# A change to a kernel

A Trainium2 kernel in raw Bass. Each change is traced through the code before it is run; then its result is given, and at the end why.

## The inputs

From the reference program:

~~~python
D_MODEL = 1024
BATCH = 1
SEQ = 1024
DEPTH = 1
N_META = 16
BLK = 128
WINDOW = 128
ROPE_THETA = 10000.0
EPS = 1e-6
NEG_INF = -1e30
SWA_HQ = 8
SWA_HKV = 2
SWA_G = SWA_HQ // SWA_HKV
SWA_DH = 64
DIFF_H = 8
DIFF_DQ = 32
DIFF_DV = 2 * DIFF_DQ
IN_WIDTHS = (SWA_HQ * SWA_DH, SWA_HKV * SWA_DH, SWA_HKV * SWA_DH,
             DIFF_H * 2 * DIFF_DQ, DIFF_H * 2 * DIFF_DQ, DIFF_H * DIFF_DV)
IN_WIDTH = 2304
MIX_WIDTH = SWA_HQ * SWA_DH + DIFF_H * DIFF_DV
N_EXPERTS = 32
TOP_K = 4
D_FF = D_MODEL
SWIGLU_LIMIT = 7.0
SWIGLU_ALPHA = 1.702
MOE_BLK = 128
kernel_name = "hymba_swa_sink_diffattn_gptoss_moe"
_drawn_inputs = setup_inputs
def setup_inputs(seed: int = 0) -> dict:
    key = jax.random.key(seed)
    ks = jax.random.split(key, 24)
    f32 = jnp.float32
    def nrm(k, shape, s):
        return jax.random.normal(k, shape, f32) * s
    def gain(k, shape):
        return 1.0 + 0.05 * jax.random.normal(k, shape, f32)
    return {
        "x": nrm(ks[0], (BATCH, SEQ, D_MODEL), 1.0),
        "meta_tokens": nrm(ks[1], (N_META, D_MODEL), 1.0),
        "g_attn": gain(ks[2], (DEPTH, D_MODEL)),
        "w_in": nrm(ks[3], (DEPTH, D_MODEL, IN_WIDTH), D_MODEL ** -0.5),
        "g_q_swa": gain(ks[4], (DEPTH, SWA_DH)),
        "g_k_swa": gain(ks[5], (DEPTH, SWA_DH)),
        "g_q_diff": gain(ks[6], (DEPTH, DIFF_DQ)),
        "g_k_diff": gain(ks[7], (DEPTH, DIFF_DQ)),
        "sink_swa": nrm(ks[8], (DEPTH, SWA_HQ), 0.5),
        "lambda_q1": nrm(ks[9], (DEPTH, DIFF_DQ), 0.1),
        "lambda_k1": nrm(ks[10], (DEPTH, DIFF_DQ), 0.1),
        "lambda_q2": nrm(ks[11], (DEPTH, DIFF_DQ), 0.1),
        "lambda_k2": nrm(ks[12], (DEPTH, DIFF_DQ), 0.1),
        "g_diff_head": gain(ks[13], (DEPTH, DIFF_DV)),
        "w_out": nrm(ks[14], (DEPTH, MIX_WIDTH, D_MODEL), MIX_WIDTH ** -0.5),
        "g_ffn": gain(ks[15], (DEPTH, D_MODEL)),
        "w_router": nrm(ks[16], (DEPTH, D_MODEL, N_EXPERTS), D_MODEL ** -0.5),
        "b_router": nrm(ks[17], (DEPTH, N_EXPERTS), 0.01),
        "w_mlp1": nrm(ks[18], (DEPTH, N_EXPERTS, D_MODEL, 2 * D_FF), D_MODEL ** -0.5),
        "b_mlp1": nrm(ks[19], (DEPTH, N_EXPERTS, 2 * D_FF), 0.02),
        "w_mlp2": nrm(ks[20], (DEPTH, N_EXPERTS, D_FF, D_MODEL), D_FF ** -0.5),
        "b_mlp2": nrm(ks[21], (DEPTH, N_EXPERTS, D_MODEL), 0.02),
    }
def setup_inputs(seed=0):
    import zlib
    import numpy as np
    out = dict(_drawn_inputs(seed))
    spreads = {}
    factors = {'g_q_swa': 5.522,
     'g_k_swa': 3.717,
     'sink_swa': 8.0,
     'lambda_q2': 3.492,
     'b_mlp1': 5.73,
     'b_mlp2': 6.584}
    for name, (base, spread) in spreads.items():
        noise = np.random.default_rng([zlib.crc32(name.encode()), seed]).standard_normal(out[name].shape)
        drawn = base * np.exp(spread * noise) if base else spread * noise
        out[name] = __import__('jax').numpy.asarray(drawn.astype(out[name].dtype))
    for name, factor in factors.items():
        out[name] = (out[name] * factor).astype(out[name].dtype)
    return out
~~~

## The kernel

This version passes the check below. Parts that the changes do not touch are left out, as marked.

~~~python
import math
from contextlib import ExitStack
import numpy as np
import concourse.bass as bass
from concourse import mybir
F32 = mybir.dt.float32
F32R = mybir.dt.float32r
I32 = mybir.dt.int32
U32 = mybir.dt.uint32
ALU = mybir.AluOpType
ACT = mybir.ActivationFunctionType
AX = mybir.AxisListType
P = 128
D = 1024
KC = D // P
SEQ = 1024
NT = SEQ // P
N_META = 16
# ... lines 19 to 23 left out
HD, DQ, DV = 8, 32, 64
# ... lines 25 to 28 left out
N_EXP, TOP_K = 32, 4
LIMIT, ALPHA = 7.0, 1.702
GLU_LIMIT = LIMIT / (1.0 + math.exp(-ALPHA * LIMIT))
CAP = SEQ
JOB = 2 * P
FEW = P // 2
MAX_JOBS = N_EXP + SEQ * TOP_K // JOB - 1
NJ = 64
# ... lines 37 to 39 left out
    def step(ins):
        n[0] += 1
        ins.then_inc(sem, 1)
        eng.wait_ge(sem, n[0])
# ... lines 44 to 47 left out
def project(nc, a, v_all, qk_dram):
    with ExitStack() as ctx:
        sb = lambda n, s, d=F32: ctx.enter_context(nc.sbuf_tensor(n, s, d))
        used = []
        def sem(n):
            used.append(nc.alloc_semaphore(n + "_in"))
            return used[-1]
        T = NT + 1
        RAW, RING, GW = 4, 13, 512
# ... lines 57 to 60 left out
        rows = [P] * NT + [N_META]
# ... lines 62 to 69 left out
        wlo = sb("w_in_lo", [P, RING, GW], F32R)
# ... lines 71 to 78 left out
        ident = sb("ident1", [P, P])
# ... lines 80 to 87 left out
        ss = sb("ss1", [P, T])
        rs = sb("rs1", [P, T])
# ... lines 90 to 99 left out
        ss_done, std_done, rs_done, u_done = sem("ss_done"), sem("std_done"), sem("rs_done"), sem("u_done")
# ... lines 101 to 437 left out
C_ID, C_TRI, C_EXP, C_BASE, C_JOB, C_STEP, C_W = 0, 128, 256, 288, 320, 384, 388
class FirstPieces:
    SLOTS = 4
    def __init__(self, nc, ctx):
        self.raw = ctx.enter_context(nc.sbuf_tensor("raw_first", [P, self.SLOTS, 2048], F32, side="right"))
        self.landed = [ctx.enter_context(nc.semaphore(f"w_landed{i}")) for i in range(self.SLOTS)]
    def w_out(self):
        return self.raw[:, :, :].rearrange("p s (k n) -> p (s k) n", n=D)
    def load(self, sp, a):
        w1 = a["w_mlp1"][0, 0].rearrange("(h k p) n -> h p k n", h=2, p=P)
        for k in range(self.SLOTS):
# ... lines 449 to 461 stand in the diff
        sb = lambda n, s, d=F32: ctx.enter_context(nc.sbuf_tensor(n, s, d, side="right"))
        self.nc = nc
        self.first = first
        self.w_sb = first.w_out()
# ... lines 466 to 468 left out
        self.gf = sb("g_ffn_sb", [P, D])
        self.cst = sb("cst", [P, C_W])
        self.ones = sb("ones", [P, P])
        self.landed = ctx.enter_context(nc.semaphore("route_landed"))
    def load(self, sp, a):
        landed = self.landed
        sp.dma_start(self.cst[:, :], a["consts"][:, :]).then_inc(landed, 16)
# ... lines 476 to 484 left out
class DiffStacks:
    def __init__(self, nc, ctx):
        sb = lambda n, s, d=F32: ctx.enter_context(nc.sbuf_tensor(n, s, d))
        sem = lambda n: ctx.enter_context(nc.semaphore(n))
        self.q_st = sb("q_st", [P, 2, 2, SEQ], F32R)
        self.k_st = sb("k_st", [P, 2, 2, KEYS], F32R)
        self.ident = sb("ident2", [P, P])
# ... lines 492 to 498 left out
    def load_head(self, sp, qk_dram, h):
        for j in range(4):
            rows = slice(32 * j, 32 * j + 32)
# ... lines 502 to 504 left out
def attend_diff(nc, a, v_all, mixed, qk_dram, stacks, weights):
    with ExitStack() as ctx:
        sb = lambda n, s, d=F32: ctx.enter_context(nc.sbuf_tensor(n, s, d))
        sem = lambda n: ctx.enter_context(nc.semaphore(n))
        ps = lambda n, s: ctx.enter_context(nc.psum_tensor(n, s, F32))
        q_st, k_st, ident, lam = stacks.q_st, stacks.k_st, stacks.ident, stacks.lam
# ... lines 511 to 524 left out
        t_ps = ps("t_ps", [P, 2, 512])
        x_ps = ps("x_ps", [P, 512])
        o_ps = ps("o_ps", [P, 512])
# ... lines 528 to 757 left out
def attend_window(nc, a, v_all, mixed, qk_dram, stacks):
    with ExitStack() as ctx:
        sb = lambda n, s, d=F32: ctx.enter_context(nc.sbuf_tensor(n, s, d))
        sem = lambda n: ctx.enter_context(nc.semaphore(n))
        ps = lambda n, s: ctx.enter_context(nc.psum_tensor(n, s, F32))
# ... lines 763 to 770 left out
        ident = sb("ident3", [P, P])
# ... lines 772 to 777 left out
        t_ps = ps("ta_ps", [P, 2, 512])
        o_ps = ps("oa_ps", [P, 512])
# ... lines 780 to 792 left out
        which = [0 if t == 0 else 2 if t == NT - 1 else 1 for t in range(NT)]
        nchunk = [len(bands[u // HKV]) + 1 for u in range(U)]
        before = [sum(nchunk[:u]) for u in range(U + 1)]
# ... lines 796 to 924 left out
        def _(act):
            for n in range(U + 2):
# ... lines 927 to 929 left out
                if n < U:
# ... lines 931 to 934 left out
                    for j in range(G):
                        act.activation(sm[:, b, j, 0:w], sm[:, b, j, 0:w], ACT.Exp, bias=nm[:, b, j:j + 1],
                                       accum_out=ls[:, b, j:j + 1]).then_inc(exp_done, 1)
                    act.wait_ge(sink_in, n + 1)
                    act.activation(xs[:, b, :], xs[:, b, :], ACT.Exp).then_inc(sink_exp, 1)
                if n >= 2:
                    u = n - 2
                    act.wait_ge(o_ready, u + 1)
# ... lines 943 to 949 stand in the diff
        ps = lambda n, s: ctx.enter_context(nc.psum_tensor(n, s, F32))
        w_sb, wr, br, gd, gf = weights.w_sb, weights.wr, weights.br, weights.gd, weights.gf
        cst, ones, landed = weights.cst, weights.ones, weights.landed
# ... lines 953 to 956 left out
        wo_hi = sb("w_out_hi", [P, KC, D], F32R)
# ... lines 958 to 964 stand in the diff
        rs = sb("rs4", [P, NT])
# ... lines 966 to 977 left out
        none = sb("none", [P, JOB, 2], U32)
        gsum = sb("gsum", [P, NT])
        ec = sb("ec", [N_EXP, 8])
# ... lines 981 to 991 stand in the diff
        hs_done, hstd_done, head_done = sem("hs4_done"), sem("hstd4_done"), sem("head_done")
        wo_high, wo_low = sem("w_out_high"), sem("w_out_low")
        tm_ready, mt_high, mt_low = sem("tm_ready"), sem("mt_high"), sem("mt_low")
        o_ready, h2_done = sem("o4_ready"), sem("h2_done")
        ss_done, std_done, v_done = sem("ss4_done"), sem("std4_done"), sem("v_done")
        tv_ready, vt_done = sem("tv_ready"), sem("vt_done")
# ... lines 998 to 1004 stand in the diff
        NL = RouteWeights.LOADS
        def piece(i):
# ... lines 1007 to 1012 stand in the diff
                if t >= 2:
                    sp.wait_ge(h2_done, 2 * (t - 1))
                sp.dma_start(xs[:, t % 2, :], a["x"][0, t * P:(t + 1) * P, :]).then_inc(x_sem[t % 2], 16)
            load_x(0)
# ... lines 1017 to 1026 stand in the diff
                    sp.wait_ge(wo_high, 8)
                    sp.wait_ge(wo_low, 8)
# ... lines 1029 to 1039 stand in the diff
            pool.wait_ge(ready, 2)
            pool.dma_start(slot_dram.rearrange("(p n) c -> p (n c)", p=P), none[:, :, :].rearrange("p n c -> p (n c)")
# ... lines 1042 to 1044 left out
            for t in range(NT):
                pool.wait_ge(dst_done, t + 1)
                for k in range(TOP_K):
# ... lines 1048 to 1054 stand in the diff
            def head_std(t):
                act.wait_ge(hs_done, t + 1)
                act.activation(hr[:, :], hs[:, :], ACT.Sqrt, bias=eps[:, 1:2], scale=1.0 / DV).then_inc(hstd_done, 1)
            def copy_mt(t):
                act.wait_ge(tm_ready, t + 1)
                if t >= 2:
                    act.wait_ge(o_ready, 2 * (t - 1))
                act.copy(mt_hi[:, t % 2, :, :], turned()).then_inc(mt_high, 1)
# ... lines 1063 to 1068 stand in the diff
            head_std(0)
            copy_mt(0)
# ... lines 1071 to 1086 stand in the diff
                    act.wait_ge(h2_done, 2 * (t + 1))
# ... lines 1088 to 1100 stand in the diff
        @block.vector
        def _(dve):
# ... lines 1103 to 1109 left out
            def heads(t):
# ... lines 1111 to 1115 left out
                dve.tensor_reduce(hs[:, :], hsq[:, :].rearrange("p (h d) -> p h d", d=DV), AX.X, ALU.add).then_inc(hs_done, 1)
# ... lines 1117 to 1119 left out
                dve.tensor_tensor(v, v, gd[:, :].unsqueeze(1).broadcast_to((P, HD, DV)), ALU.mult).then_inc(head_done, 1)
            def copy_mt(t):
                dve.wait_ge(mt_high, t + 1)
                dve.tensor_tensor(mt_lo[:, t % 2, :, :], turned(), mt_hi[:, t % 2, :, :].bitcast(F32), ALU.subtract
                                  ).then_inc(mt_low, 1)
            def low_w(i):
                k, n = piece(i)
                dve.wait_ge(wo_high, i + 1)
# ... lines 1128 to 1143 stand in the diff
                step(dve.tensor_tensor(lg[:, :], r_ps[:, 0:N_EXP], br[:, :], ALU.add))
                step(dve.max(top[:, u, :], lg[:, :]))
                dve.tensor_tensor(gates[:, u, :], top[:, u, 0:TOP_K], top[:, u, 0:1].broadcast_to((P, TOP_K)), ALU.subtract
# ... lines 1147 to 1152 left out
                dve.tensor_reduce(sel[:, :], chosen[:, :, :].rearrange("p k e -> p e k"), AX.X, ALU.add).then_inc(sel_done, 1)
            def place(u):
# ... lines 1155 to 1160 left out
                for k in range(TOP_K):
                    step(dve.tensor_tensor_reduce(junk[:, :], chosen[:, k, :], pos[:, :], 1.0, 0.0, ALU.mult, ALU.add,
                                                  dst[:, u, k:k + 1]))
                step(dve.tensor_tensor(acc[:, :], acc[:, :], sel[:, :], ALU.add))
# ... lines 1165 to 1172 stand in the diff
            copy_mt(0)
            for i in range(4, 8):
# ... lines 1175 to 1184 stand in the diff
                    heads(t + 2)
# ... lines 1186 to 1194 stand in the diff
            dve.wait_ge(cnt_ready, 1)
            step(dve.tensor_copy(ec[:, 2:3], r_ps[0:N_EXP, 64:65]))
            step(dve.tensor_scalar(ej[:, 0, 0:4], cst[0:N_EXP, C_STEP:C_STEP + 4], ec[:, 2:3], None, ALU.is_lt))
            dve.tensor_reduce(ec[:, 1:2], ej[:, 0, 0:4], AX.X, ALU.add).then_inc(jobs_step, 1)
# ... lines 1199 to 1201 left out
            step(dve.tensor_tensor(ec[:, 3:4], ec[:, 4:5], ec[:, 1:2], ALU.add))
# ... lines 1203 to 1208 stand in the diff
            step(dve.scalar_tensor_tensor(out=jf[0:1, 4, :], in0=jf[0:1, 3, :], scalar=-float(JOB), in1=jf[0:1, 2, :],
                                          op0=ALU.mult, op1=ALU.add))
# ... lines 1211 to 1216 left out
            step(dve.scalar_tensor_tensor(out=jf[0:1, 4, :], in0=jf[0:1, 0, :], scalar=float(CAP), in1=jf[0:1, 3, :],
                                          op0=ALU.mult, op1=ALU.add))
            step(dve.tensor_copy(jobs[0:1, 0, :], jf[0:1, 0, :]))
# ... lines 1220 to 1225 stand in the diff
            pe.wait_ge(landed, 16 * NL)
            pe.wait_ge(ones_set, 1)
            def transpose_mixed(t):
# ... lines 1229 to 1234 stand in the diff
            def project_out(t, b, k0, k1):
                if b == 0:
                    pe.wait_ge(mt_low, t + 1)
                    if t >= 2:
                        pe.wait_ge(h2_done, 2 * (t - 1))
                for k in range(k0, k1):
                    if t == 0:
                        pe.wait_ge(wo_low, KC // 2 * b + k // 2 + 1)
                    out, n = o_ps[:, 2 * (t % 2) + b, :], slice(512 * b, 512 * b + 512)
                    pe.matmul(out, mt_hi[:, t % 2, k, :], wo_hi[:, k, n], start=(k == 0), stop=False)
                    pe.matmul(out, mt_hi[:, t % 2, k, :], wo_lo[:, k, n], start=False, stop=False)
                    ins = pe.matmul(out, mt_lo[:, t % 2, k, :], wo_hi[:, k, n], start=False, stop=(k == KC - 1))
                if k1 == KC:
# ... lines 1248 to 1258 stand in the diff
                if t >= 1:
                    pe.wait_ge(dst_done, t)
                for k in range(KC):
                    ins = pe.matmul(r_ps[:, 0:N_EXP], vt[:, k, :], wr[:, k, :], start=(k == 0), stop=(k == KC - 1))
                ins.then_inc(r_ready, 1)
            def ranks(t):
# ... lines 1265 to 1290 stand in the diff
                      ).then_inc(cnt_ready, 1)
            pe.wait_ge(jobs_step, 2)
# ... lines 1293 to 1299 stand in the diff
        ps = lambda n, s: ctx.enter_context(nc.psum_tensor(n, s, F32))
        NP = 12
        RAW, SPL, AHEAD, OWN = 6, 4, 3, 3
        PK = KC // 2
# ... lines 1304 to 1310 stand in the diff
        ht_lo = sb("ht_lo", [P, 2, KC, P], F32R)
        sg = sb("sg", [P, 2, 512])
        lin = sb("lin", [P, 2, 512])
        low = sb("low_rows", [FEW, 512])
        gf = sb("g_few", [FEW, 512])
# ... lines 1316 to 1328 stand in the diff
        G, LIN = 0, 1
        w_landed = [*first.landed, *[sem(f"w_landed{i}") for i in range(first.SLOTS, RAW)]]
# ... lines 1331 to 1337 stand in the diff
        half0_ready = sem("half0_ready")
        g_in, g_out, l_in, l_out, y_out = pair("g_read"), pair("gated"), pair("l_read"), pair("clamped"), pair("y_read")
        h_ready = pair("h_ready")
        t_ready, t_hi, t_lo = pair("t_ready"), pair("t_hi"), pair("t_lo")
# ... lines 1342 to 1354 stand in the diff
        L = bass.ds
        def job_value(eng, row, j, top):
            return eng.value_load(jobs[0:1, row, L(j, 1)], min_val=0, max_val=top)
        def job_count(eng):
            return eng.value_load(jobs[0:1, 3, 0:1], min_val=1, max_val=MAX_JOBS)
        def turn(eng, op, j, *args):
# ... lines 1361 to 1363 left out
            with eng.Else():
                with eng.If(both < 2):
# ... lines 1366 to 1374 stand in the diff
        def await_bank(eng, j, k, half, kind):
            if half == 0 and kind != "one":
                eng.wait_ge(half0_ready, j * len(DONE) + (DONE.index(k) + 2))
            else:
                eng.wait_ge(w_used, j * NP + (SPL + k + 1))
        @block.sync
        def _(sp):
            def load(k, e):
# ... lines 1383 to 1388 left out
                else:
                    src = w2[L(e, 1), kk - 8, :, :, :].rearrange("o p k n -> (o p) k n")
# ... lines 1391 to 1397 stand in the diff
                load(k, e0)
# ... lines 1399 to 1412 left out
            for half in range(2):
                sp.wait_ge(y_stored[half], n * 16)
            sp.sem_inc(passed, 1)
        @block.gpsimd
        def _(pool):
            def load_idx(j):
                base = job_value(pool, 1, j, N_EXP * CAP - JOB)
                src = slot_dram[L(base, JOB), :].rearrange("(h p) c -> p h c", p=P)
                pool.dma_start(idn[:, :, :], src).then_inc(idx_landed, 16)
            def gather(half):
                pool.indirect_dma_start(out=xg[:, half, :], out_offset=None, in_=v_dram[:, :],
                                        in_offset=bass.IndirectOffsetOnAxis(ap=idn[:, half, 0:1], axis=0),
                                        bounds_check=SEQ - 1, oob_is_err=False).then_inc(x_landed[half], 16)
# ... lines 1426 to 1446 stand in the diff
            pool.wait_ge(idx_landed, 16)
            pool.wait_ge(x0_ready, 1)
            gather(0)
            n = job_count(pool)
            with pool.Fori(0, n) as j:
# ... lines 1452 to 1454 left out
                pool.wait_ge(idx_kept, j * 2 + 2)
                pool.sem_inc(passed, 1)
                keep(idm, idn, idx_held)
                for half in range(2):
                    pool.wait_ge(x_landed[half], j * 16 + 32)
                pool.wait_ge(idx_held, j * 2 + 2)
                pool.sem_inc(passed, 1)
                load_idx(j + 2)
                pool.wait_ge(idx_landed, j * 16 + 32)
# ... lines 1464 to 1469 left out
                for half in range(2):
                    pool.wait_ge(y_out[half], j + 2)
                    pool.sem_inc(passed, 1)
                    pool.indirect_dma_start(out=sums[:, :],
                                            out_offset=bass.IndirectOffsetOnAxis(ap=idc[:, half, 0:1], axis=0),
                                            in_=ys[:, half, :], in_offset=None, bounds_check=SEQ - 1,
                                            oob_is_err=False, compute_op=ALU.add).then_inc(y_stored[half], 16)
                for half in range(2):
                    pool.wait_ge(y_stored[half], j * 16 + 16)
                pool.sem_inc(passed, 1)
                keep(idc, idm, idx_kept)
            pool.wait_ge(x_landed[0], n * 16 + 32)
            pool.wait_ge(x_landed[1], n * 16 + 16)
            pool.wait_ge(idx_landed, n * 16 + 16)
            pool.sem_inc(passed, 1)
        @block.scalar
        def _(act):
            act.preload_act_table(ACT.Gelu_apprx_sigmoid)
            act.sem_inc(g_out[0], 1)
            act.sem_inc(g_out[1], 1)
            act.sem_inc(y_out[0], 1)
            act.sem_inc(y_out[1], 1)
            act.sem_inc(t_hi[1], 1)
            act.sem_inc(x1_hi, 1)
            def split(j, k):
                act.wait_ge(w_landed[k % RAW], j * 32 + 16 * (k // RAW + 1))
                act.wait_ge(w_used, j * NP + (k + 1))
                act.copy(whi[:, k % SPL, :], raw(k)).then_inc(hi_done, 1)
            def glu(j, c, half, kind):
                m = FEW if half and kind == "few" else P
                act.wait_ge(g_in[half], j * 2 + (c + 2))
                act.activation(sg[0:m, half, :], sg[0:m, half, :], ACT.Gelu_apprx_sigmoid).then_inc(g_out[half], 1)
            def low_glu(j, c):
                await_bank(act, j, 4 * c + 1, 1, "few")
                act.wait_ge(gf_in, j * 6 + (2 * c + 1))
                act.copy(low[:, :], gl_ps[FEW:P, G, 1, :]).then_inc(low_in, 1)
            def low_lin(j, c):
                await_bank(act, j, 4 * c + 3, 1, "few")
                act.wait_ge(gf_in, j * 6 + (2 * c + 2))
                act.copy(low[:, :], gl_ps[FEW:P, LIN, 1, :]).then_inc(low_in, 1)
# ... lines 1510 to 1535 left out
            def body(j, kind):
# ... lines 1537 to 1551 left out
                for k in range(NP):
# ... lines 1553 to 1565 left out
                    if k == 8:
                        if kind != "one":
                            keep_x0(j + 1)
                        for half in halves:
# ... lines 1570 to 1582 stand in the diff
            with act.Fori(0, n) as j:
                turn(act, body, j)
        @block.vector
        def _(dve):
# ... lines 1587 to 1666 left out
            def body(j, kind):
# ... lines 1668 to 1684 left out
                for k in range(NP):
# ... lines 1686 to 1707 left out
                        keep_x0(j + 1)
# ... lines 1709 to 1724 stand in the diff
        @block.tensor
        def _(pe):
            pe.sem_inc(w_used, SPL)
            for s in (*t_ready, x1_ready, half0_ready):
                pe.sem_inc(s, 1)
            def transpose_x0(j):
                pe.wait_ge(x_landed[0], j * 16 + 16)
# ... lines 1732 to 1734 left out
            def transpose_x1(j, kind):
                pe.wait_ge(x_landed[1], j * 16 + 16)
# ... lines 1737 to 1761 left out
            def first(j, k, half, few):
# ... lines 1763 to 1790 left out
            def body(j, kind):
# ... lines 1792 to 1812 left out
                for k in range(2, NP):
# ... lines 1814 to 1830 left out
                    if k == 7 and kind != "one":
# ... lines 1832 to 1852 stand in the diff
def build(nc, a, out):
    dram = lambda n, s, d=F32: nc.dram_tensor(n, s, d, kind="Internal").ap()
    qk_dram = dram("qk_dram", [2, R_W, KEYS])
    v_dram = dram("v_dram", [SEQ, D])
    sums = out[0, :, :]
    slot_dram = dram("slot_dram", [N_EXP * CAP, 2], U32)
    with nc.sbuf_tensor("gates", [P, NT, TOP_K], F32) as gates, nc.sbuf_tensor("jobs", [1, 4, NJ], I32) as jobs, \
            nc.sbuf_tensor("picks", [P, NT, TOP_K], F32) as picks, ExitStack() as whole:
        with ExitStack() as late:
            with ExitStack() as early:
                v_all = early.enter_context(nc.sbuf_tensor("v_all", [P, NT + 1, 640], F32))
                project(nc, a, v_all, qk_dram)
                first = FirstPieces(nc, whole)
                mixed = late.enter_context(nc.sbuf_tensor("mixed", [P, NT, D], F32, side="right"))
                stacks = DiffStacks(nc, early)
# ... lines 1868 to 1876 stand in the diff
    for d in (DH, DQ):
# ... lines 1878 to 1916 left out
~~~

## The check

Each version is built for the chip and then run in the instruction-level simulator with its race detector on. The run must end, and the outputs must be finite and agree with the reference within bounds. A version can fail by a data race, a semaphore race, a deadlock, NaN or inf, wrong values, a read of memory that it has not written, or a refusal by the build. The simulator fills memory that was never written with NaN and refuses most reads of bytes that still belong to an earlier tile.

## Change 1, to the kernel above

~~~diff
--- before.py
+++ after.py
@@ -449,13 +449,16 @@
             n0 = (0, D)[k // 2]
             sp.dma_start(self.raw[:, k, :].rearrange("p (k n) -> p k n", n=512), w1[k % 2, :, :, n0:n0 + 512]
                          ).then_inc(self.landed[k], 16)
-class BiasRows:
-    HIGH, LOW = slice(N_EXP, 2 * N_EXP), slice(2 * N_EXP, 3 * N_EXP)
+class FirstRows:
     def __init__(self, nc, ctx):
         sb = lambda n, s, d=F32: ctx.enter_context(nc.sbuf_tensor(n, s, d))
+        sem = lambda n: ctx.enter_context(nc.semaphore(n))
         self.ident = sb("ident5", [P, P])
-        self.dense = sb("dense_gates", [P, NT, 3, N_EXP])
-        self.b2_p = sb("b2_parts", [3 * N_EXP, D], F32R)
+        self.xg = sb("xg", [P, 2, D])
+        self.idn = sb("idn", [P, 2, 2], U32)
+        self.last = sb("last_sum", [P, D])
+        self.x_landed = [sem("x_gathered_a"), sem("x_gathered_b")]
+        self.sums_stored = sem("sums_stored")
 class RouteWeights:
     LOADS = 8
     def __init__(self, nc, ctx, first):
@@ -943,7 +946,7 @@
                     if u >= 2:
                         act.wait_ge(ob_ready, u - 1)
                     act.copy(ot[:, u % 2, :], o_ps[0:DV, :]).then_inc(ot_done, 1)
-def route(nc, a, mixed, gates, picks, jobs, bias, sums, v_dram, slot_dram, weights):
+def route(nc, a, mixed, gates, picks, jobs, rows1, sums, v_dram, slot_dram, weights):
     with ExitStack() as ctx:
         sb = lambda n, s, d=F32: ctx.enter_context(nc.sbuf_tensor(n, s, d))
         sem = lambda n: ctx.enter_context(nc.semaphore(n))
@@ -958,7 +961,6 @@
         wo_lo = sb("w_out_lo", [P, KC, D], F32R)
         mt_hi = sb("mt_hi", [P, 2, KC, P], F32R)
         mt_lo = sb("mt_lo", [P, 2, KC, P], F32R)
-        h2 = sb("h2", [P, 2, D])
         vs = sb("vs", [P, 2, D])
         vt = sb("vt", [P, KC, P])
         ss = sb("ss4", [P, NT])
@@ -981,11 +983,14 @@
         ej = sb("ej", [N_EXP, 3, NJ])
         jf = sb("jf", [1, 6, NJ])
         b2 = sb("b2", [3 * N_EXP, D])
+        b2_p = sb("b2_parts", [3 * N_EXP, D], F32R)
+        dense = sb("dense_gates", [P, 2, 3, N_EXP])
+        gates_p = sb("gates_parts", [3 * N_EXP, 2, P], F32R)
+        HIGH, LOW = slice(N_EXP, 2 * N_EXP), slice(2 * N_EXP, 3 * N_EXP)
         share = sb("share", [P, TOP_K, N_EXP])
         tm_ps, tv_ps = ps("tm_ps", [P, 2, 512]), ps("tv_ps", [P, 512])
         o_ps, r_ps = ps("o4_ps", [P, 4, 512]), ps("r_ps", [P, 512])
         x_sem = [sem(f"x4_landed{i}") for i in range(2)]
-        h2_sem = [sem(f"h2_stored{i}") for i in range(2)]
         v_sem = [sem(f"v_stored{i}") for i in range(2)]
         cleared, scattered = sem("slots_cleared"), sem("slots_written")
         ready, ones_set, codes_set = sem("consts4_set"), sem("ones_set"), sem("codes_set")
@@ -998,7 +1003,10 @@
         r_ready, lg_done, sel_done, rank_ready, dst_done = (sem("r_ready"), sem("lg_done"), sem("sel_done"),
                                                             sem("rank_ready"), sem("dst_done"))
         gates_in, gates_exp = sem("gates_in"), sem("gates_exp")
-        b2_landed, b2_high = sem("b2_landed"), sem("b2_high")
+        b2_landed, b2_high, b2_low = sem("b2_landed"), sem("b2_high"), sem("b2_low")
+        dense_done, gt_ready, gt_high, gt_low = sem("dense_done"), sem("gates_turned"), sem("gates_high"), sem("gates_low")
+        row_ready, row_added = sem("bias_row_ready"), sem("bias_row_added")
+        idx_first, rows_set = sem("idx_first"), sem("rows_set")
         cnt_ready, jobs_step, jobs_in = sem("cnt_ready"), sem("jobs_step"), sem("jobs_in")
         dve_chain = sem("dve_chain4")
         block = ctx.enter_context(nc.Block())
@@ -1007,6 +1015,13 @@
             b, k = divmod(i, KC // 2)
             return slice(2 * k, 2 * k + 2), slice(512 * b, 512 * b + 512)
         turned = lambda: tm_ps[:, :, :].rearrange("p b (c n) -> p (b c) n", n=P)
+        gt_ps = tv_ps[0:3 * N_EXP, 0:P]
+        def h2(t):
+            return mixed[:, t, :] if t < NT - 1 else rows1.last[:, :]
+        def row_bank(u):
+            return o_ps[:, 0:2, :] if u in (NT - 3, NT - 1) else tm_ps[:, :, :]
+        def tv_bank(t, b):
+            return o_ps[:, 2 + b, :] if t == NT - 1 else tv_ps[:, :]
         @block.sync
         def _(sp):
             def load_x(t):
@@ -1017,10 +1032,11 @@
             load_x(1)
             for i in range(3):
                 sp.dma_start(b2[i * N_EXP:(i + 1) * N_EXP, :], a["b_mlp2"][0]).then_inc(b2_landed, 16)
-            sp.dma_start(bias.ident[:, :], a["consts"][:, C_ID:C_ID + P]).then_inc(b2_landed, 16)
+            sp.dma_start(rows1.ident[:, :], a["consts"][:, C_ID:C_ID + P]).then_inc(b2_landed, 16)
+            def store_sum(u):
+                sp.wait_ge(row_added, u + 1)
+                sp.dma_start(sums[u * P:(u + 1) * P, :], h2(u)).then_inc(rows1.sums_stored, 16)
             for t in range(NT):
-                sp.wait_ge(h2_done, 2 * (t + 1))
-                sp.dma_start(sums[t * P:(t + 1) * P, :], h2[:, t % 2, :]).then_inc(h2_sem[t % 2], 16)
                 if t + 2 < NT:
                     load_x(t + 2)
                 if t == 1:
@@ -1029,11 +1045,17 @@
                     weights.first.load(sp, a)
                 sp.wait_ge(v_done, t + 1)
                 sp.dma_start(v_dram[t * P:(t + 1) * P, :], vs[:, t % 2, :]).then_inc(v_sem[t % 2], 16)
-            for i in range(2):
-                sp.wait_ge(h2_sem[i], 16 * (NT // 2))
-                sp.wait_ge(v_sem[i], 16 * (NT // 2))
+                if t >= 4:
+                    store_sum(t - 4)
+            for u in range(NT - 4, NT - 1):
+                store_sum(u)
+            sp.wait_ge(scattered, 16 * NT * TOP_K)
+            sp.dma_start(rows1.idn[:, :, :], slot_dram[0:JOB, :].rearrange("(h p) c -> p h c", p=P)).then_inc(idx_first, 16)
+            store_sum(NT - 1)
+            sp.wait_ge(rows1.sums_stored, 16 * (NT - 1))
         @block.gpsimd
         def _(pool):
+            pool.memset(rows1.xg[:, :, :], 0.0).then_inc(rows_set, 1)
             pool.memset(none[:, :, 1], 0).then_inc(ready, 1)
             pool.iota(none[:, :, 0], pattern=[[1, JOB]], base=SEQ, channel_multiplier=0).then_inc(ready, 1)
             pool.iota(code[:, :, :, 0], pattern=[[P, NT], [0, TOP_K]], base=0, channel_multiplier=1).then_inc(codes_set, 1)
@@ -1048,7 +1070,14 @@
                     pool.indirect_dma_start(out=slot_dram[:, :],
                                             out_offset=bass.IndirectOffsetOnAxis(ap=dsti[:, t, k:k + 1], axis=0),
                                             in_=code[:, t, k, :], in_offset=None).then_inc(scattered, 16)
-            pool.wait_ge(scattered, 16 * NT * TOP_K)
+            for i in range(2):
+                pool.wait_ge(v_sem[i], 16 * (NT // 2))
+            pool.wait_ge(rows_set, 1)
+            pool.wait_ge(idx_first, 16)
+            for half in range(2):
+                pool.indirect_dma_start(out=rows1.xg[:, half, :], out_offset=None, in_=v_dram[:, :],
+                                        in_offset=bass.IndirectOffsetOnAxis(ap=rows1.idn[:, half, 0:1], axis=0),
+                                        bounds_check=SEQ - 1, oob_is_err=False).then_inc(rows1.x_landed[half], 16)
         @block.scalar
         def _(act):
             act.wait_ge(ones_set, 1)
@@ -1063,6 +1092,11 @@
             def high_w(i):
                 k, n = piece(i)
                 act.copy(wo_hi[:, k, n], w_sb[:, k, n]).then_inc(wo_high, 1)
+            def high_gates(u):
+                act.wait_ge(gt_ready, u + 1)
+                if u >= 2:
+                    act.wait_ge(row_ready, u - 1)
+                act.copy(gates_p[:, u % 2, :], gt_ps).then_inc(gt_high, 1)
             act.wait_ge(landed, 16 * NL)
             for i in range(4):
                 high_w(i)
@@ -1071,16 +1105,18 @@
             for i in range(4, 8):
                 high_w(i)
             head_std(1)
-            for t in range(NT + 1):
+            for t in range(NT + 3):
+                if 3 <= t:
+                    high_gates(t - 3)
                 if t + 1 < NT:
                     copy_mt(t + 1)
-                if t >= 1:
+                if 1 <= t <= NT:
                     u = t - 1
                     for b in range(2):
                         act.wait_ge(tv_ready, 2 * u + b + 1)
                         if b == 0 and u >= 1:
                             act.wait_ge(r_ready, u)
-                        act.copy(vt[:, 4 * b:4 * b + 4, :], tv_ps[:, :].rearrange("p (c n) -> p c n", n=P)).then_inc(vt_done, 1)
+                        act.copy(vt[:, 4 * b:4 * b + 4, :], tv_bank(u, b).rearrange("p (c n) -> p c n", n=P)).then_inc(vt_done, 1)
                 if t + 2 < NT:
                     head_std(t + 2)
                 if t < NT:
@@ -1088,13 +1124,13 @@
                     if t >= 2:
                         act.wait_ge(tv_ready, 2 * (t - 1))
                         act.wait_ge(v_sem[t % 2], 16 * (t // 2))
-                    act.activation(vs[:, t % 2, :], h2[:, t % 2, :], ACT.Square, accum_out=ss[:, t:t + 1]).then_inc(ss_done, 1)
+                    act.activation(vs[:, t % 2, :], h2(t), ACT.Square, accum_out=ss[:, t:t + 1]).then_inc(ss_done, 1)
                     act.wait_ge(ss_done, t + 1)
                     act.activation(rs[:, t:t + 1], ss[:, t:t + 1], ACT.Sqrt, bias=eps[:, 0:1], scale=1.0 / D).then_inc(std_done, 1)
-                if t == 3:
+                if t == 2:
                     act.wait_ge(b2_landed, 64)
-                    act.copy(bias.b2_p[:, :], b2[:, :]).then_inc(b2_high, 1)
-                if t >= 1:
+                    act.copy(b2_p[:, :], b2[:, :]).then_inc(b2_high, 1)
+                if 1 <= t <= NT:
                     u = t - 1
                     act.wait_ge(gates_in, u + 1)
                     act.activation(gates[:, u, :], gates[:, u, :], ACT.Exp, accum_out=gsum[:, u:u + 1]).then_inc(gates_exp, 1)
@@ -1128,16 +1164,13 @@
                 dve.tensor_tensor(wo_lo[:, k, n], w_sb[:, k, n], wo_hi[:, k, n].bitcast(F32), ALU.subtract).then_inc(wo_low, 1)
             def residual(t, b):
                 dve.wait_ge(x_sem[t % 2], 16 * (t // 2 + 1))
-                if t >= 2:
-                    dve.wait_ge(v_done, t - 1)
-                    dve.wait_ge(h2_sem[t % 2], 16 * (t // 2))
                 dve.wait_ge(o_ready, 2 * t + b + 1)
-                dve.tensor_tensor(h2[:, t % 2, 512 * b:512 * b + 512], o_ps[:, 2 * (t % 2) + b, :],
+                dve.tensor_tensor(h2(t)[:, 512 * b:512 * b + 512], o_ps[:, 2 * (t % 2) + b, :],
                                   xs[:, t % 2, 512 * b:512 * b + 512], ALU.add).then_inc(h2_done, 1)
             def normalise(t):
                 dve.wait_ge(std_done, t + 1)
                 step(dve.reciprocal(rs[:, t:t + 1], rs[:, t:t + 1]))
-                dve.scalar_tensor_tensor(out=vs[:, t % 2, :], in0=h2[:, t % 2, :], scalar=rs[:, t:t + 1], in1=gf[:, :],
+                dve.scalar_tensor_tensor(out=vs[:, t % 2, :], in0=h2(t), scalar=rs[:, t:t + 1], in1=gf[:, :],
                                          op0=ALU.mult, op1=ALU.mult).then_inc(v_done, 1)
             def choose(u):
                 dve.wait_ge(r_ready, u + 1)
@@ -1165,8 +1198,19 @@
                 dve.tensor_copy(dsti[:, u, :], dst[:, u, :]).then_inc(dst_done, 1)
                 step(dve.tensor_tensor(share[:, :, :], chosen[:, :, :], gates[:, u, :].unsqueeze(2).broadcast_to((P, TOP_K, N_EXP)),
                                        ALU.mult))
-                step(dve.tensor_reduce(bias.dense[:, u, :, :], share[:, :, :].rearrange("p k e -> p e k").unsqueeze(1)
-                                       .broadcast_to((P, 3, N_EXP, TOP_K)), AX.X, ALU.add))
+                if u >= 2:
+                    dve.wait_ge(gt_ready, u - 1)
+                dve.tensor_reduce(dense[:, u % 2, :, :], share[:, :, :].rearrange("p k e -> p e k").unsqueeze(1)
+                                  .broadcast_to((P, 3, N_EXP, TOP_K)), AX.X, ALU.add).then_inc(dense_done, 1)
+            def low_gates(u):
+                dve.wait_ge(gt_high, u + 1)
+                dve.tensor_tensor(gates_p[HIGH, u % 2, :], gt_ps[HIGH, :], gates_p[HIGH, u % 2, :].bitcast(F32), ALU.subtract
+                                  ).then_inc(gt_low, 1)
+            def add_row(u):
+                dve.wait_ge(row_ready, u + 1)
+                dve.wait_ge(v_done, u + 1)
+                dve.tensor_tensor(h2(u).rearrange("p (b n) -> p b n", n=512), row_bank(u),
+                                  h2(u).rearrange("p (b n) -> p b n", n=512), ALU.add).then_inc(row_added, 1)
             heads(0)
             for i in range(4):
                 low_w(i)
@@ -1175,10 +1219,16 @@
                 low_w(i)
             heads(1)
             for t in range(NT + 2):
+                if 3 <= t <= NT:
+                    low_gates(t - 3)
+                if 4 <= t <= NT - 1:
+                    add_row(t - 4)
                 if t < NT:
                     residual(t, 0)
                 if t + 1 < NT:
                     copy_mt(t + 1)
+                if t == NT + 1:
+                    low_gates(NT - 2)
                 if t >= 2:
                     place(t - 2)
                 if t + 2 < NT:
@@ -1186,9 +1236,12 @@
                 if t < NT:
                     residual(t, 1)
                     normalise(t)
-                if t == 4:
+                if t == 3:
                     dve.wait_ge(b2_high, 1)
-                    step(dve.tensor_tensor(bias.b2_p[bias.LOW], b2[bias.LOW, :], bias.b2_p[bias.LOW].bitcast(F32), ALU.subtract))
+                    dve.tensor_tensor(b2_p[LOW], b2[LOW, :], b2_p[LOW].bitcast(F32), ALU.subtract).then_inc(b2_low, 1)
+                if t == NT:
+                    add_row(NT - 4)
+                    add_row(NT - 3)
                 if 1 <= t <= NT:
                     choose(t - 1)
             step(dve.memset(ec[:, :], 1.0))
@@ -1203,6 +1256,7 @@
             step(dve.tensor_scalar(ej[:, 0, :], cst[0:N_EXP, C_JOB:C_JOB + NJ], ec[:, 3:4], None, ALU.is_ge))
             step(dve.tensor_scalar(ej[:, 1, :], cst[0:N_EXP, C_JOB:C_JOB + NJ], ec[:, 4:5], None, ALU.is_ge))
             dve.tensor_tensor(ej[:, 2, :], ej[:, 1, :], ej[:, 0, :], ALU.subtract).then_inc(jobs_step, 1)
+            low_gates(NT - 1)
             dve.wait_ge(cnt_ready, 3)
             step(dve.tensor_copy(jf[0:1, 0:3, :], r_ps[0:1, 128:128 + 3 * NJ].rearrange("p (r n) -> p r n", n=NJ)))
             step(dve.tensor_tensor(jf[0:1, 3, :], cst[0:1, C_JOB:C_JOB + NJ], jf[0:1, 1, :], ALU.subtract))
@@ -1220,6 +1274,8 @@
             step(dve.tensor_copy(jobs[0:1, 1, :], jf[0:1, 4, :]))
             step(dve.tensor_copy(jobs[0:1, 2, :], jf[0:1, 5, :]))
             step(dve.tensor_copy(jobs[0:1, 3, 0:1], r_ps[0:1, 127:128]))
+            add_row(NT - 2)
+            add_row(NT - 1)
         @block.tensor
         def _(pe):
             ident = cst[:, C_ID:C_ID + P]
@@ -1229,6 +1285,8 @@
                 pe.wait_ge(head_done, t + 1)
                 if t >= 1:
                     pe.wait_ge(mt_low, t)
+                if t >= 5:
+                    pe.wait_ge(row_added, t - 4)
                 for k in range(KC):
                     ins = pe.transpose(tm_ps[:, k // 4, (k % 4) * P:(k % 4 + 1) * P], mixed[:, t, k * P:(k + 1) * P], ident)
                 ins.then_inc(tm_ready, 1)
@@ -1248,11 +1306,15 @@
                     ins.then_inc(o_ready, 1)
             def transpose_v(t, b):
                 pe.wait_ge(v_done, t + 1)
-                if 2 * t + b >= 1:
+                if t == NT - 1:
+                    pe.wait_ge(h2_done, 2 * NT)
+                elif 2 * t + b >= 1:
                     pe.wait_ge(vt_done, 2 * t + b)
+                    if b == 0 and t >= 2:
+                        pe.wait_ge(gt_low, t - 1)
                 for c in range(4):
                     k = 4 * b + c
-                    ins = pe.transpose(tv_ps[:, c * P:(c + 1) * P], vs[:, t % 2, k * P:(k + 1) * P], ident)
+                    ins = pe.transpose(tv_bank(t, b)[:, c * P:(c + 1) * P], vs[:, t % 2, k * P:(k + 1) * P], ident)
                 ins.then_inc(tv_ready, 1)
             def logits(t):
                 pe.wait_ge(vt_done, 2 * t + 2)
@@ -1265,26 +1327,55 @@
                 pe.wait_ge(sel_done, t + 1)
                 pe.matmul(r_ps[:, 32:64], ones[:, :], acc[:, :], start=True, stop=False)
                 pe.matmul(r_ps[:, 32:64], cst[:, C_TRI:C_TRI + P], sel[:, :], start=False, stop=True).then_inc(rank_ready, 1)
+            def turn_gates(u):
+                pe.wait_ge(dense_done, u + 1)
+                pe.wait_ge(vt_done, 2 * min(u + 2, NT - 1))
+                if u >= 1:
+                    pe.wait_ge(gt_low, u)
+                pe.transpose(gt_ps, dense[:, u % 2, :, :].rearrange("p i e -> p (i e)"), ident).then_inc(gt_ready, 1)
+            def bias_row(u):
+                pe.wait_ge(gt_low, u + 1)
+                if u == 0:
+                    pe.wait_ge(b2_low, 1)
+                if u < NT - 4:
+                    pe.wait_ge(mt_low, u + 5)
+                elif u == NT - 3:
+                    pe.wait_ge(h2_done, 2 * (NT - 1))
+                else:
+                    pe.wait_ge(row_added, NT - 2 if u == NT - 1 else NT - 3 if u == NT - 2 else u)
+                for c in range(2):
+                    ins = pe.matmul(row_bank(u)[:, c, :], gates_p[:, u % 2, :], b2_p[:, 512 * c:512 * c + 512], start=True, stop=True)
+                ins.then_inc(row_ready, 1)
             transpose_mixed(0)
-            for t in range(NT + 2):
-                if t < NT:
-                    project_out(t, 0, 0, KC)
+            for t in range(NT):
+                project_out(t, 0, 0, KC)
                 if t + 1 < NT:
                     transpose_mixed(t + 1)
                 if t >= 2:
                     ranks(t - 2)
-                if 1 <= t <= NT:
+                if t >= 1:
                     transpose_v(t - 1, 0)
-                if t < NT:
-                    project_out(t, 1, 0, KC // 2)
-                if 1 <= t <= NT:
+                project_out(t, 1, 0, KC // 2)
+                if t >= 1:
                     transpose_v(t - 1, 1)
-                if t < NT:
-                    project_out(t, 1, KC // 2, KC)
-                if 1 <= t <= NT:
+                project_out(t, 1, KC // 2, KC)
+                if t >= 3:
+                    bias_row(t - 3)
+                if t >= 1:
                     logits(t - 1)
+                if t >= 2:
+                    turn_gates(t - 2)
+            transpose_v(NT - 1, 0)
+            transpose_v(NT - 1, 1)
+            ranks(NT - 2)
+            bias_row(NT - 3)
+            logits(NT - 1)
+            turn_gates(NT - 2)
+            ranks(NT - 1)
+            bias_row(NT - 2)
             pe.wait_ge(dst_done, NT)
             pe.matmul(r_ps[0:N_EXP, 64:65], acc[:, :], ones[:, 0:1], start=True, stop=True).then_inc(cnt_ready, 1)
+            turn_gates(NT - 1)
             pe.wait_ge(jobs_step, 1)
             pe.matmul(r_ps[0:1, 127:128], ec[:, 1:2], ones[0:N_EXP, 0:1], start=True, stop=True)
             pe.matmul(r_ps[0:N_EXP, 65:66], cst[0:N_EXP, C_TRI:C_TRI + N_EXP], ec[:, 1:2], start=True, stop=True
@@ -1293,7 +1384,8 @@
             pe.matmul(r_ps[0:1, 128:128 + NJ], ones[0:N_EXP, 0:1], ej[:, 0, :], start=True, stop=True)
             pe.matmul(r_ps[0:1, 128 + NJ:128 + 2 * NJ], ec[:, 1:2], ej[:, 0, :], start=True, stop=True)
             pe.matmul(r_ps[0:1, 128 + 2 * NJ:128 + 3 * NJ], ec[:, 2:3], ej[:, 2, :], start=True, stop=True).then_inc(cnt_ready, 1)
-def experts(nc, a, first, bias, jobs, v_dram, slot_dram, sums):
+            bias_row(NT - 1)
+def experts(nc, a, first, rows1, jobs, v_dram, slot_dram, sums):
     with ExitStack() as ctx:
         sb = lambda n, s, d=F32: ctx.enter_context(nc.sbuf_tensor(n, s, d))
         sem = lambda n: ctx.enter_context(nc.semaphore(n))
@@ -1304,7 +1396,7 @@
         later = sb("raw_later", [P, RAW - first.SLOTS, PK * 512])
         whi = sb("whi", [P, SPL, PK * 512], F32R)
         wlo = sb("wlo", [P, SPL, PK * 512], F32R)
-        xg = sb("xg", [P, 2, D])
+        xg = rows1.xg
         xt_hi = sb("xt_hi", [P, 2, KC, P], F32R)
         xt_lo = sb("xt_lo", [P, 2, KC, P], F32R)
         ht_hi = sb("ht_hi", [P, 2, KC, P], F32R)
@@ -1316,13 +1408,10 @@
         hh = sb("hh", [P, 2, 512])
         ys = sb("ys", [P, 2, D])
         b1 = sb("b1", [P, 2 * D])
-        idn = sb("idn", [P, 2, 2], U32)
+        idn = rows1.idn
         idm = sb("idm", [P, 2, 2], U32)
         idc = sb("idc", [P, 2, 2], U32)
-        ident = bias.ident
-        rows = sb("bias_rows", [P, OWN, 2, 512])
-        ys_parts = lambda half: ys[:, half, :].rearrange("p (c n) -> p c n", n=512)
-        stage = [sg[:, :, :], lin[:, :, :], hh[:, :, :], ys_parts(0), ys_parts(1), *[rows[:, i, :, :] for i in range(OWN)]]
+        ident = rows1.ident
         gl_ps = ps("gl_ps", [P, 2, 2, 512])
         y_ps = ps("y_ps", [P, 2, 512])
         t_ps = ps("t5_ps", [P, 2, 512])
@@ -1331,7 +1420,6 @@
         def raw(k):
             s = k % RAW
             return first.raw[:, s, :] if s < first.SLOTS else later[:, s - first.SLOTS, :]
-        setup = sem("setup5")
         hi_done, lo_done, w_used = sem("hi_split"), sem("lo_split"), sem("w_used")
         b1_landed, b1_spread, b1_used = sem("b1_landed"), sem("b1_spread"), sem("b1_used")
         pair = lambda n: [sem(n + "_a"), sem(n + "_b")]
@@ -1342,13 +1430,10 @@
         x0_ready, x0_hi, x0_lo = sem("x0_turned"), sem("x0_hi"), sem("x0_lo")
         x1_ready, x1_hi, x1_lo = sem("x1_turned"), sem("x1_hi"), sem("x1_lo")
         low_in, gf_in = sem("low_rows_in"), sem("few_summed")
-        y_stored, x_landed = pair("y_stored"), pair("x_gathered")
-        idx_first, idx_landed, idx_held, idx_kept = sem("idx_first"), sem("idx_landed"), sem("idx_held"), sem("idx_kept")
+        y_stored, x_landed = pair("y_stored"), rows1.x_landed
+        idx_landed, idx_held, idx_kept = sem("idx_landed"), sem("idx_held"), sem("idx_kept")
         dve_chain = sem("dve_chain5")
         passed = sem("wait_passed")
-        gt_ready, gt_copied, gt_low = sem("gates_turned"), sem("gates_copied"), sem("gates_low")
-        b_ready, b_copied = sem("bias_ready"), pair("bias_copied")
-        b_stored = pair("bias_stored")
         block = ctx.enter_context(nc.Block())
         w1 = a["w_mlp1"][0].rearrange("e (h k p) n -> e h p k n", h=2, p=P)
         w2 = a["w_mlp2"][0].rearrange("e (c k p) n -> e c p k n", c=4, p=P)
@@ -1366,9 +1451,6 @@
                     op(j, "few", *args)
                 with eng.Else():
                     op(j, "two", *args)
-        gates_p = wlo[0:3 * N_EXP, SPL - 1, 0:NT * P]
-        def bias_banks(t):
-            return gl_ps[:, :, 1, :] if t % 2 else y_ps[:, :, :]
         def cols4(ap):
             return ap.rearrange("p (k m) -> p k m", m=P)
         DONE = (1, 3, 5, 7, 11)
@@ -1391,7 +1473,6 @@
                     sp.dma_start(raw(k).rearrange("p (k n) -> p k n", n=D), src).then_inc(w_landed[s], 16)
             def load_bias(e):
                 sp.dma_start(b1[0:1, :], a["b_mlp1"][0, L(e, 1), :]).then_inc(b1_landed, 16)
-            sp.dma_start(idn[:, :, :], slot_dram[0:JOB, :].rearrange("(h p) c -> p h c", p=P)).then_inc(idx_first, 16)
             n = job_count(sp)
             e0 = job_value(sp, 0, 0, N_EXP - 1)
             for k in range(first.SLOTS, RAW):
@@ -1426,21 +1507,11 @@
             def keep(to, of, done):
                 pool.tensor_copy(to[:, :, 0], of[:, :, 0]).then_inc(done, 1)
                 pool.tensor_copy(to[:, :, 1].bitcast(F32), of[:, :, 1].bitcast(F32)).then_inc(done, 1)
-            pool.memset(xg[:, :, :], 0.0).then_inc(setup, 1)
-            pool.wait_ge(setup, 1)
-            pool.wait_ge(idx_first, 16)
-            for half in range(2):
-                gather(half)
             pool.wait_ge(b1_landed, 16)
             pool.partition_broadcast(b1[:, :], b1[0:1, :], channels=P).then_inc(b1_spread, 1)
-            for t in range(NT):
-                pool.wait_ge(b_copied[t % 2], t // 2 + 1)
-                pool.dma_start(sums[t * P:(t + 1) * P, :].rearrange("p (c n) -> p c n", n=512), stage[t], accum_op=ALU.add
-                               ).then_inc(b_stored[0 if t < 3 else 1], 16)
             for half in range(2):
                 pool.wait_ge(x_landed[half], 16)
-            pool.wait_ge(b_stored[0], 16 * 3)
-            pool.wait_ge(b_stored[1], 16 * (NT - 3))
+            pool.wait_ge(rows1.sums_stored, 16 * NT)
             keep(idc, idn, idx_kept)
             pool.wait_ge(idx_kept, 2)
             load_idx(1)
@@ -1570,13 +1641,8 @@
                             keep_h(j, 1, half, kind)
                 for half in halves:
                     finish(j, half, kind)
-            act.wait_ge(gt_ready, 1)
-            act.copy(gates_p, t_ps[0:3 * N_EXP, :, :].rearrange("e b n -> e (b n)")).then_inc(gt_copied, 1)
             for k in range(AHEAD):
                 split(0, k)
-            for t in range(0, NT, 2):
-                act.wait_ge(b_ready, t + 1)
-                act.copy(stage[t], bias_banks(t)).then_inc(b_copied[0], 1)
             keep_x0(0)
             act.sem_inc(low_in, 1)
             n = job_count(act)
@@ -1709,16 +1775,9 @@
                     split(j, k + AHEAD)
                 if kind == "few":
                     few_finish(j)
-            dve.wait_ge(gt_copied, 1)
-            dve.tensor_tensor(gates_p[bias.HIGH], t_ps[bias.HIGH, :, :].rearrange("e b n -> e (b n)"),
-                              gates_p[bias.HIGH].bitcast(F32), ALU.subtract).then_inc(gt_low, 1)
             for k in range(AHEAD):
                 split(0, k)
-            for t in range(1, NT, 2):
-                dve.wait_ge(b_ready, t + 1)
-                dve.tensor_copy(stage[t], bias_banks(t)).then_inc(b_copied[1], 1)
             keep_x0(0)
-            dve.wait_ge(b_stored[0], 16 * 3)
             n = job_count(dve)
             with dve.Fori(0, n) as j:
                 turn(dve, body, j)
@@ -1832,21 +1891,7 @@
                         for half in halves:
                             pe.wait_ge(t_lo[half], j * 2 + (half + 1))
                         transpose_x0(j + 1)
-            for t in range(NT):
-                ins = pe.transpose(t_ps[0:3 * N_EXP, t // 4, (t % 4) * P:(t % 4 + 1) * P],
-                                   bias.dense[:, t, :, :].rearrange("p i e -> p (i e)"), ident[:, :])
-            ins.then_inc(gt_ready, 1)
-            pe.wait_ge(gt_low, 1)
-            for t in range(NT):
-                if t >= 2:
-                    pe.wait_ge(b_copied[t % 2], t // 2)
-                for c in range(2):
-                    ins = pe.matmul(bias_banks(t)[:, c, :], gates_p[:, t * P:(t + 1) * P], bias.b2_p[:, 512 * c:512 * c + 512],
-                                    start=True, stop=True)
-                ins.then_inc(b_ready, 1)
             transpose_x0(0)
-            for half in range(2):
-                pe.wait_ge(b_copied[half], NT // 2)
             n = job_count(pe)
             with pe.Fori(0, n) as j:
                 turn(pe, body, j)
@@ -1868,9 +1913,9 @@
                 attend_window(nc, a, v_all, mixed, qk_dram, stacks)
                 weights = RouteWeights(nc, late, first)
                 attend_diff(nc, a, v_all, mixed, qk_dram, stacks, weights)
-            bias = BiasRows(nc, whole)
-            route(nc, a, mixed, gates, picks, jobs, bias, sums, v_dram, slot_dram, weights)
-        experts(nc, a, first, bias, jobs, v_dram, slot_dram, sums)
+            rows1 = FirstRows(nc, whole)
+            route(nc, a, mixed, gates, picks, jobs, rows1, sums, v_dram, slot_dram, weights)
+        experts(nc, a, first, rows1, jobs, v_dram, slot_dram, sums)
 def rope_table():
     pos = np.concatenate([np.arange(N_META, KEYS), np.arange(N_META)]).astype(np.float32)
     cols = []
~~~

### Trace

1. The diff in order:
- `BiasRows` becomes `FirstRows`: ident, xg, idn, `last`, `x_landed`, `sums_stored`, all living in `whole`.
- `route`: h2 and `h2_sem` go. `b2_p`, `dense` (two slots) and `gates_p` (two slots) come in.
- Helpers: `gt_ps` in tv_ps, `h2(t)` in mixed or `last`, `row_bank` in o_ps 0-1 or tm_ps, `tv_bank` in tv_ps or o_ps 2-3.
- sync: `store_sum`, first index load, final wait. pool: xg memset, first gathers.
- scalar: `high_gates`, trips to NT+3, b2 copy at t=2.
- vector: `low_gates`, `add_row`, b2 low part at t=3. tensor: `turn_gates`, `bias_row`, unrolled tail.
- `experts` loses the bias phase; `build` passes `rows1`.

2. Is mixed[:, t] free when `residual` writes h2(t)? It waits `o_ready` 2t+b+1. PE transposed mixed[:, t] before `project_out(t)`, which waits `mt_low` t+1. Transposes are finished by then. For t=7 the target is `last`, fresh memory. Closed.

3. tv_ps sharing. At PE trip t, `turn_gates(t-2)` waits `vt_done` 2t, so both halves of tile t-1 are read. The next `transpose_v(t,0)` waits `gt_low` t-1; the gates turned last are u=t-2, whose `gt_low` is t-1. At t=2: vt_done 4, then gt_low 1. Tile 7 uses o_ps 2 and 3 after `h2_done` 16, meaning residual(7) has read them. `turn_gates(6)` and `(7)` wait vt_done 14, and tile 7 does not touch tv_ps. Closed by those counts.

4. tm_ps as row bank. u=0 at trip 3 waits `mt_low` 5: transpose_mixed(4) was read by both engines. `transpose_mixed(5)` at trip 4 waits `row_added` 1. u=3 at trip 6 waits mt_low 8. u=4 waits row_added 4. u=6 waits row_added 5, so row 4 is out. u=5 uses o_ps 0-1 after h2_done 14, the read of tile 6's second half. u=7 waits row_added 6. No two engines share a bank unordered, which the Trainium skill's PSUM page makes the condition for avoiding a collision.

5. Could the first trips block? PE trip 2 ends with turn_gates(0), needing dense_done 1 from place(0), DVE trip 2, whose ranks(0) comes earlier on PE. ACT trip 3 begins high_gates(0); DVE trip 3 begins low_gates(0). bias_row(0) needs b2_low, issued on DVE after residual(3,1), whose o_ready precedes it on PE. ACT copied b2 at trip 2 after four loads, count 64. This moves.

6. The last trips. DVE trip 7: low_gates(4), add_row(3), residual(7), place(5), choose(6). PE trip 7 does bias_row(4) (row_added 4), logits(6) (dst_done 6), turn_gates(5). DVE trip 8: low_gates(5), place(6) after ranks(6), then add_row(4) and add_row(5); bias_row(5) stands before logits(7), so row_ready 6 arrives before choose(7) is needed. DVE trip 9: low_gates(6), then place(7); ranks(7) precedes bias_row(6) on PE. ACT trips 9 and 10 serve high_gates(6) and (7). turn_gates(7) precedes the jobs waits, and low_gates(7) follows the DVE step that gives the second jobs matmul its operand. bias_row(7) waits row_added 6, already met. No cycle appears.

7. Values. `gates_p` rows 0:32 and 64:96 keep high gates, 32:64 become low; `b2_p` rows 0:64 are high and 64:96 low. The product gives high·high + low·high + high·low. `high_gates(u)` waits row_ready u-1 for its slot; dense slot reuse waits gt_ready u-1. `add_row` also waits v_done u+1, so Square and normalise have read the residual without bias. It has one PSUM input, legal for VectorE. Each PSUM matmul is 512 wide. Values stand.

8. Moved reads in `experts`. xg is zeroed, `rows_set` is awaited, idn arrives under `idx_first`, and v_dram under v_sem full counts of 64. `idx_first` follows `scattered` 512. In `experts` pool waits x_landed 16 per half and sums_stored 128 before scatter-adds. All eight stores are then down, so that wait is unambiguous. ident was covered by b2_landed 64 in the earlier block.

9. Removed waits. vs was guarded by v_sem on ACT before Square, and DVE's normalise follows through std_done. The final `sp` waits on `h2_sem` are gone and replaced by sums_stored. v_sem is drained by pool instead. `load_x` still waits h2_done.

10. The replacement wait needs counting. `store_sum` uses one semaphore:
`sp.dma_start(sums[...], h2(u)).then_inc(rows1.sums_stored, 16)`.
For u=0..7 the total is 128. The order at the end is store_sum(4), (5), (6), index load, `store_sum(NT - 1)`, then `sp.wait_ge(rows1.sums_stored, 16 * (NT - 1))`, that is 112. What does 112 mean? It is meant as rows 0 to 6, the stores that read mixed, leaving only `last` in flight. But store 7 is already issued. No earlier wait on sums_stored exists.

11. Can store 7's increments count toward 112? The Trainium skill's DMA page says each participating engine posts its own +1, that completion is not FIFO per issuing engine, and that two DMAs in flight on one semaphore can pass a wait early. With store 6 having some parts still out and store 7's parts in, 112 is reached while mixed[:, 6, :] is still being read. Does any line order store 7 behind store 6's completion? `row_added` 8 waits on DVE work only, and SP does not wait for `idx_first` before it issues store 7. The `scattered` wait says nothing of stores. Nothing closes it.

12. The consequence is real: mixed lives in `late`, which is released before `experts` allocates, while pool's full wait of 128 guards DRAM accumulation. The removed code kept parity semaphores for h2, and split `b_stored` into three and five, each of these two awaited only at its full count; this wait is partial.

13. Space. Route per partition: h2 -8192, b2_p +4096, dense +768, gates_p +1024; persistent: xg +8192, last +4096, idn +16, old dense -3072, old b2_p -4096. Net +2832 bytes. The complete total needs left-out declarations, so no refusal is shown by the printed lines.

14. Weighing: schedule, banks and values close. The one open place is the wait for 112 with 128 outstanding, which different increments can meet whatever the timing. A checker of semaphores would be expected to name that before the overwrite of mixed shows as a data race. A pass remains possible if the simulator treats stores of one queue as ordered. Forecast: a semaphore race at the end of route's sync stream.

Verdict before the run: it fails with a semaphore race (chance of passing: 36 in 100).

### Result

The version failed with a semaphore race.

~~~text
SemaphoreRace: SP (I-10621) waits for semaphore $150 sums_stored >= 112, which can be met by SP (I-8912) (incremented it to 32), SP (I-8916) (incremented it to 48), SP (I-8920) (incremented it to 64), SP (I-8922) (incremented it to 80), SP (I-8924) (incremented it to 96), SP (I-8926) (incremented it to 112) and also by SP (I-8916) (incremented it to 48), SP (I-8920) (incremented it to 64), SP (I-8922) (incremented it to 80), SP (I-8924) (incremented it to 96), SP (I-8926) (incremented it to 112), SP (I-8930) (incremented it to 128): on hardware the wait may pass after either.
~~~

## Trying a fix

Steps 10 and 11 found it: `sums_stored >= 112` is SP's wait, and I-8930, which takes the count to 128, is `store_sum(NT - 1)`, standing in for I-8912 in the message's second list. The repair must order that store's increment behind the wait, keeping `last` in flight.

~~~diff
--- before.py
+++ after.py
@@ -1052,6 +1052,6 @@
             sp.wait_ge(scattered, 16 * NT * TOP_K)
             sp.dma_start(rows1.idn[:, :, :], slot_dram[0:JOB, :].rearrange("(h p) c -> p h c", p=P)).then_inc(idx_first, 16)
+            sp.wait_ge(rows1.sums_stored, 16 * (NT - 1))
             store_sum(NT - 1)
-            sp.wait_ge(rows1.sums_stored, 16 * (NT - 1))
         @block.gpsimd
         def _(pool):
~~~

At the moved wait only stores 0 to 6 are issued, exactly 112, so every increment is needed; store 7 comes after the wait. Pool's later wait for 128 needs all eight. Row 7's `row_added` does not depend on SP's wait, so no cycle arises, and no space changes. The remaining risk is a fault hidden by the first, perhaps in the early gathers or the store of `last` across the block boundary. Chance of passing: 85 in 100.

The patched version read memory that it had not written, or went out of bounds.

~~~text
RuntimeError: Attempt to read data for sbuf tensor ys (id: 122) accessed memory that's potentially conflicting with
  - mixed (line 1911, 
~~~

### A second try, on top of the first

The semaphore race is gone and a second fault, which it hid, now shows. The message, cut after `mixed (line 1911,`, says that a read of `ys` met bytes still counted as `mixed`. Pool's scatter-add reads all of `ys[:, half, :]` for both halves, whatever the job's kind. A short job likely leaves rows of `ys` unwritten, `finish` taking only `halves`. The removed `stage` copies had filled `ys_parts(0)` and `ys_parts(1)` whole, and `sg`, `lin` and `hh` too; the change dropped that first write. A repair must write `ys` before Pool reads it and before any job writes it. Pool can zero all four former stages; PE's wait before its loop, where the removed `b_copied` waits stood, orders the jobs behind that.

~~~diff
--- before.py
+++ after.py
@@ -1421,4 +1421,5 @@
             s = k % RAW
             return first.raw[:, s, :] if s < first.SLOTS else later[:, s - first.SLOTS, :]
+        setup = sem("setup5")
         hi_done, lo_done, w_used = sem("hi_split"), sem("lo_split"), sem("w_used")
         b1_landed, b1_spread, b1_used = sem("b1_landed"), sem("b1_spread"), sem("b1_used")
@@ -1510,4 +1511,7 @@
             pool.wait_ge(b1_landed, 16)
             pool.partition_broadcast(b1[:, :], b1[0:1, :], channels=P).then_inc(b1_spread, 1)
+            for buf in (ys, sg, lin, hh):
+                pool.memset(buf[:, :, :], 0.0).then_inc(setup, 1)
+            pool.wait_ge(setup, 4)
             for half in range(2):
                 pool.wait_ge(x_landed[half], 16)
@@ -1893,4 +1897,5 @@
                         transpose_x0(j + 1)
             transpose_x0(0)
+            pe.wait_ge(setup, 4)
             n = job_count(pe)
             with pe.Fori(0, n) as j:
~~~

Four memsets give exactly 4, and both Pool and PE wait for it. Job 0's writers take PSUM results that PE produces after its wait, so the zeros come first. Pool's memsets need nothing from PE, so no cycle arises, and no SBUF is added. The remaining risks are a writer in a left-out line that does not follow PE's loop, or another buffer first read unwritten; both seem less likely than a pass. Chance of passing: 84 in 100.

The patched version passed the check.

The pass confirms that both faults are gone; it was not run on a chip. The early pass is cured by order: store 7 can no longer be issued while stores 0 to 6 are out, an overlap the change had, though it may still cross into `experts`. The second try guessed at the left-out `finish`. The need to zero `sg`, `lin` and `hh` is not proven. The "must" in each try is too strict: a semaphore of its own for store 7, or a scatter-add of written rows alone, would meet the same rules.

## Why change 1 failed

For a wait for at least a count, an increment that it does not count is safe when ordered after the wait, or after the increments that it does count. Store 7 was ordered after neither. The Trainium skill's DMA page gives the ground: each engine of a DMA posts its own increment, and completion is not FIFO per issuing engine. Before the change `h2_sem` had one semaphore per parity, and SP waited at the end for the full total of each.

The second fault broke the check's rule against reads of bytes that still belong to an earlier tile; the removed staging had written all of `ys`.

The early pass is real on a chip by that page. The second run shows that `ys` is placed on bytes of `mixed`; whether a write there would overtake the late store is not shown. Unwritten rows of `ys` likely do no harm on a chip: empty slots hold indices from `SEQ` up, and `bounds_check=SEQ - 1` drops them. The zeros in `ys` therefore likely only satisfy the check.

The trace in hindsight. The forecast was right, and steps 10 and 11 decided it; their counts and waits hold. Step 12's "The consequence is real" went beyond the printed lines when written. The second run bears out part of it, that `experts` places a tensor over `mixed`, but not that bytes of tile 6 are lost.

Step 14's "The one open place" is wrong: the second run showed another fault. Step 9 did not ask who writes `ys` once the `ys_parts` staging is removed, while `in_=ys[:, half, :]` is scattered for both halves on every trip. That a job leaves rows unwritten stays likely, because the writers in `finish` are left out. That the scatter-add is the reader is inferred, since the message as printed names no instruction.

Step 13 rightly left the total open; the patched version was built, so it fits. The patched version changes none of the bank lines that steps 3 and 4 cite, and its pass speaks for them and for the order in steps 5 and 6.

To carry over. When several DMAs share a semaphore and a wait asks for less than their full sum, check that the increments left out of the count are ordered after the wait, or after the increments that it counts; otherwise give those DMAs a semaphore of their own. When a staging phase is removed, also ask which buffers it alone had filled.
